# A change to a kernel

A Trainium2 kernel in raw Bass. Each change is traced through the code before it is run; then its result is given, and at the end why.

## The inputs

From the reference program:

~~~python
D_MODEL = 2048
BATCH = 1
SEQ = 128
DEPTH = 1
DEC_BATCH = 1
DEC_SEQ = 128
PAST_LEN = 128
GRID_W = 64
GLA_W = D_MODEL // 2
CONV_W = D_MODEL - GLA_W
GLA_HEADS = 4
DV_HEAD = GLA_W // GLA_HEADS
DK_HEAD = DV_HEAD // 2
GLA_DK = GLA_HEADS * DK_HEAD
GATE_RANK = 16
GATE_TAU = 16.0
CHUNK = 64
CONV_K = 31
N_EXPERTS = 16
N_GROUPS = 4
EXPERTS_PER_GROUP = N_EXPERTS // N_GROUPS
TOP_K = 2
MOE_FF = D_MODEL // 2
EXPERT_BLOCK = 128
DEEPNORM_ALPHA = (2 * DEPTH) ** 0.25
DEEPNORM_BETA = (8 * DEPTH) ** -0.25
EPS = 1e-5
V_START = 2 * GLA_DK
V_END = V_START + GLA_W
SPLIT_POINTS = (GLA_DK, 2 * GLA_DK, V_END, V_END + GLA_W, V_END + GLA_W + GATE_RANK, V_END + GLA_W + 2 * GATE_RANK)
IN_COLS = SPLIT_POINTS[-1] + 2 * CONV_W
kernel_name = 'hybrid_gla_conformer_moe_diffusion_step'
~~~

The reference program's inputs, by name, type and shape:

~~~text
x_prompt: float32 [1, 128, 2048]
x_sample: float32 [1, 128, 2048]
state_gla: float32 [1, 1, 2, 4, 128, 256]
c: float32 [1, 2048]
c_ctx: float32 [2048]
w_mod: float32 [1, 2048, 12288]
b_mod: float32 [1, 12288]
w_in: float32 [1, 2048, 5152]
w_gate_up: float32 [1, 2, 16, 512]
b_gate: float32 [1, 2, 512]
gla_norm_g: float32 [1, 1024]
w_dw: float32 [1, 31, 1024]
b_dw: float32 [1, 1024]
conv_ln_g: float32 [1, 1024]
conv_ln_b: float32 [1, 1024]
w_out: float32 [1, 2048, 2048]
ln1_g: float32 [1, 2048]
ln1_b: float32 [1, 2048]
ln2_g: float32 [1, 2048]
ln2_b: float32 [1, 2048]
w_router: float32 [2048, 16]
b_router: float32 [16]
w_e_gate: float32 [1, 16, 2048, 1024]
w_e_up: float32 [1, 16, 2048, 1024]
w_e_down: float32 [1, 16, 1024, 2048]
~~~

## The kernel

This version passes the check below. Parts that the changes do not touch are left out, as marked.

~~~python
from contextlib import ExitStack
import concourse.bass as bass
from concourse import mybir
ALU = mybir.AluOpType
ACT = mybir.ActivationFunctionType
F32 = mybir.dt.float32
I32 = mybir.dt.int32
U32 = mybir.dt.uint32
AX = mybir.AxisListType
P = 128
G = 2
D = 2048
KT = D // P
BANK = 512
NQ = D // BANK
HEADS, DK, DV = 4, 128, 256
HALF = 64
CAP = 128
ONE, TWO = 32, 64
CONV_W = 1024
CC = CONV_W // P
TAPS, PAD = 31, 15
RANK = 16
NE, NGRP, PER = 16, 4, 4
FF = 1024
FT = FF // P
EPS = 1e-5
ALPHA = 2.0 ** 0.25
TAU = 16.0
QSCALE = DK ** -0.5
SLOTS = 8
DEEP = 12
UNIT = 2048
SEG_UNITS = KT
PASS_UNITS = 8
PASSES_IN = 5
PASS_COL = (4128, 3104, 0, 1024, 2048)
Z_COL = 3072
ZPARTS = 3
GATE_BANKS = {1: (1, 2), 0: (2, 3)}
U_BANKS = (5, 6, 0, 5)
BACK_BANKS = ((6, 0), (1, 0))
SUM_BANK = 4
H2T_BANKS = (0, 1, 2, 5)
STEP_UNITS = 24
PRE_UNITS = 6 * SEG_UNITS + (PASSES_IN + 2) * PASS_UNITS
SEG5_DVE = 8
PE_UNITS = PRE_UNITS - SEG_UNITS - SEG5_DVE
MAX_EXTRA = G * P * 2 // (CAP + 1)
NSTEP = NE + MAX_EXTRA
C_ID, C_INCF, C_RESTF, C_INCB, C_RESTB, C_BEFORE, C_ONES, C_IOTA, C_SEL = [P * i for i in range(9)]
C_SUM = C_SEL + 8 * P
C_KEY = C_SUM + 2
C_J = C_KEY + 32
C_EXP = C_J + 16 * MAX_EXTRA
C_OFF = C_EXP + NSTEP + 1
C_END = C_OFF + NSTEP + 1
def hybrid_step(nc, x_prompt, x_sample, state_gla, c, c_ctx, w_mod, b_mod, w_in, w_gate_up, b_gate,
# ... lines 59 to 61 left out
    with ExitStack() as ctx:
        def sb(name, shape, dt=F32):
            return ctx.enter_context(nc.sbuf_tensor(name, shape, dt))
        scratch = nc.dram_tensor("rows_scratch", (4, G, D), F32).ap()
        def sem(name):
            return ctx.enter_context(nc.semaphore(name))
        ps = [ctx.enter_context(nc.psum_tensor(f"bank{i}", [P, BANK], F32)) for i in range(8)]
        ring = sb("ring", [P, SLOTS, UNIT])
        xres = sb("xres", [P, G, D])
        hT = sb("hT", [P, KT, G * P])
# ... lines 72 to 86 left out
        def part(t, at, *dims):
            n = 1
            for d in dims:
                n *= d
            v = t[:, at:at + n]
            if len(dims) == 2:
                return v.rearrange("p (a b) -> p a b", a=dims[0])
            if len(dims) == 3:
                return v.rearrange("p (a b c) -> p a b c", a=dims[0], b=dims[1])
            return v
# ... lines 97 to 99 left out
        tapT = part(late, UNIT + 1536, CC, 32)
# ... lines 101 to 108 left out
        wz = part(arena, 0, KT, 32)
        zT = part(arena, 2048, 256)
        wgu = part(arena, 5120, 2, BANK)
        taprow = part(arena, 4096, 1024)
        posb = part(arena, 6144, D)
        rows = arena[0:88, 8192:8192 + P]
# ... lines 115 to 125 left out
        UW = P + 2 * PAD
# ... lines 127 to 134 left out
        XT = part(work, 0, KT, CAP)
# ... lines 136 to 149 left out
        ident = const[:, C_ID:C_ID + P]
        incl = [const[:, C_INCF:C_INCF + P], const[:, C_INCB:C_INCB + P]]
        rest = [const[:, C_RESTF:C_RESTF + P], const[:, C_RESTB:C_RESTB + P]]
        before = const[:, C_BEFORE:C_BEFORE + P]
# ... lines 154 to 157 left out
        def buffer(sl):
            if sl < SLOTS:
                return ring[:, sl, :]
            if sl < SLOTS + 2:
                return hT[:, KT // 2 * (sl - SLOTS):KT // 2 * (sl - SLOTS + 1), :].rearrange("p k t -> p (k t)")
            return late[:, UNIT * (sl - SLOTS - 2):UNIT * (sl - SLOTS - 1)]
        slot = [sem(f"slot{i}") for i in range(DEEP)]
        used = sem("weights_used")
        s_zero = sem("zeroed")
        s_const, s_rows, s_tap, s_wz, s_wgu, s_s0, s_wr, s_bmod, s_ln, s_lnb, s_ln2 = [
            sem(n) for n in ("const_in", "rows_in", "taps_in", "wz_in", "wgu_in", "s0_in", "router_in",
                             "bmod_in", "ln1_in", "ln1_bcast_in", "ln2_bcast_in")]
# ... lines 170 to 173 left out
        rows_ps, tap_ps, cond_rdy, tap_rdy, xpos = [sem(n) for n in (
            "rows_ps", "tap_ps", "cond_ready", "tap_ready", "pos_added")]
        xT_ps, xT_ev, part_ev, col_ps, bcol_rdy, col_rdy, h_dve, h_act = [sem(n) for n in (
            "xT_ps", "xT_evacuated", "modpart_evacuated", "modcol_ps", "bcol_ready", "modcol_ready",
            "h1_prompt", "h1_sample")]
# ... lines 179 to 181 left out
        z_ps, z_ev, gate_ps, gate_out, gate_rdy = [sem(n) for n in (
            "z_ps", "z_evacuated", "gate_ps", "gate_out", "gate_ready")]
# ... lines 184 to 208 left out
        wmod2, win2, wout2 = w_mod[0], w_in[0], w_out[0]
        def pass_bank(p, i):
            return (4 * p + i) % 7
        def pass_end(p):
            return 2 * SEG_UNITS + PASS_UNITS * (1 + p) + (0, 0, 0, PASS_UNITS - 1, PASS_UNITS)[p]
        def seg_slice(q):
            return slice(32 * q, 32 * q + 32)
        def for_steps(eng, one, two, four):
# ... lines 217 to 230 left out
        def _(sp):
            n = 0
            by_pe, by_dve = [], []
            def unit(dst, src, dve_unit=False):
                nonlocal n
                if n >= SLOTS:
                    if n - SLOTS in by_dve:
                        sp.wait_ge(g1_acc, G * (by_dve.index(n - SLOTS) + 1))
                    else:
                        sp.wait_ge(used, by_pe.index(n - SLOTS) + 1)
                (by_dve if dve_unit else by_pe).append(n)
                sp.dma_start(dst, src).then_inc(slot[n % SLOTS], 16)
                n += 1
            def segment(s, kts=range(KT)):
                for kt in kts:
                    unit(ring[:, n % SLOTS, :], wmod2[kt * P:(kt + 1) * P, s * D:(s + 1) * D],
                         s == 2 or s == 5 and kt < SEG5_DVE)
            def first_mod(qb):
                for s in range(2):
                    for u in range(4):
                        unit(ring[:, n % SLOTS, :].rearrange("p (i n) -> p i n", i=4),
                             wmod2[u * 512:(u + 1) * 512, s * D + qb * BANK:s * D + (qb + 1) * BANK]
                             .rearrange("(i p) n -> p i n", i=4))
            def wide_pass(w, col, us=range(PASS_UNITS), seg=None, kt0=0):
                for i, u in enumerate(us):
                    unit(ring[:, n % SLOTS, :].rearrange("p (i n) -> p i n", i=2),
                         w[u * 256:(u + 1) * 256, col:col + 1024].rearrange("(i p) n -> p i n", i=2))
                    if seg is not None:
                        segment(seg, [kt0 + i])
            first_mod(0)
            for qb in range(1, NQ):
                first_mod(qb)
                wide_pass(win2, PASS_COL[0], (2 * qb - 2, 2 * qb - 1))
            wide_pass(win2, PASS_COL[0], (6, 7))
            for p in range(1, PASSES_IN):
                wide_pass(win2, PASS_COL[p], seg=(None, 2, 2, 3, None)[p], kt0=8 * ((p - 1) % 2))
            segment(3, range(8, KT))
            segment(4)
            wide_pass(wout2, 0, seg=5)
            wide_pass(wout2, 1024)
            segment(5, range(SEG5_DVE, KT))
            def expert(t, e, first=False):
                for i in range(STEP_UNITS):
# ... lines 274 to 282 left out
                    if first and i < SLOTS:
                        sp.wait_ge(used, PE_UNITS + i - SLOTS + 1)
                    elif first and i == SLOTS:
                        sp.wait_ge(lg_ps, 2)
                    elif first and i == SLOTS + 2:
                        sp.wait_ge(g2_row, 32)
                    elif not first or i >= DEEP:
                        sp.wait_ge(used, t * STEP_UNITS + (PE_UNITS + i - DEEP + 1))
                    sp.dma_start(dst, src).then_inc(slot[sl], 16)
            for t in range(NE):
# ... lines 293 to 300 left out
        def _(pool):
            for t in (condT[:, :, :], modrow[:, :, :], lnrow[:, :, :], wgu, uT):
                nc.gpsimd.memset(t, 0.0).then_inc(s_zero, 1)
            nc.gpsimd.memset(zT, 1.0).then_inc(s_zero, 1)
            def gates(g):
                for d in range(2):
                    pool.wait_ge(gate_out, 4 * (1 - g) + 2 * d + 2)
                    nc.gpsimd.tensor_tensor(gg[:, g, d, :], gg[:, g, d, :], grelu[:, d, :], ALU.add).then_inc(gate_rdy, 1)
            def add_segment(s):
                pool.wait_ge(seg_out, 1)
                nc.gpsimd.tensor_tensor(modrow[:, s - 2, :], modrow[:, s - 2, :], segrow, ALU.add).then_inc(seg_add, 1)
# ... lines 312 to 329 left out
        def _(act):
            n = 0
            def link(ins):
                nonlocal n
                n += 1
                ins.then_inc(ach, 1)
                act.wait_ge(ach, n)
            r128 = lambda a: a.rearrange("(k p) -> k p", p=P)
            act.dma_start(rows[0:16, :], r128(c_ctx)).then_inc(s_cond, 16)
            act.dma_start(rows[16:32, :], r128(c[0])).then_inc(s_cond, 16)
            act.dma_start(ident, table[:, C_ID:C_ID + P]).then_inc(s_ident, 16)
            act.wait_ge(s_cond, 32)
            nc.scalar.activation(rows[0:32, :], rows[0:32, :], ACT.Silu).then_inc(silu_c, 1)
            act.dma_start(xres[:, 0, :], x_prompt[0]).then_inc(s_x[0], 16)
            act.dma_start(rows[32:40, :], r128(gla_norm_g[0])).then_inc(s_rows, 16)
            act.dma_start(rows[40:48, :], r128(conv_ln_g[0])).then_inc(s_rows, 16)
            act.dma_start(rows[48:56, :], r128(conv_ln_b[0])).then_inc(s_rows, 16)
            act.dma_start(rows[56:88, :], r128(b_mod[0, 0:2 * D])).then_inc(s_rows, 16)
            act.dma_start(const[:, C_SUM:C_SUM + 2], table[:, C_SUM:C_SUM + 2]).then_inc(s_sum, 16)
            act.dma_start(xres[:, 1, :], x_sample[0]).then_inc(s_x[1], 16)
            act.dma_start(posb, pos).then_inc(s_x[1], 16)
            act.wait_ge(xT_ev, 8)
            for kt in range(KT):
                q, j = divmod(kt, NQ)
                act.wait_ge(col_rdy, q + 1)
                nc.scalar.activation(hT[:, kt, P:2 * P], hT[:, kt, P:2 * P], ACT.Identity,
                                     bias=modcol[:, 0, q, j, 1:2], scale=modcol[:, 1, q, j, 1:2]).then_inc(h_act, 1)
            act.dma_start(wz, win2[:, Z_COL:Z_COL + 32].rearrange("(k p) n -> p k n", p=P)).then_inc(s_wz, 16)
            act.dma_start(const[:, P:C_SEL], table[:, P:C_SEL]).then_inc(s_const, 16)
            act.dma_start(const[:, C_SUM + 2:C_END], table[:, C_SUM + 2:C_END]).then_inc(s_const, 16)
            act.dma_start(taprow[0:TAPS, :], w_dw[0]).then_inc(s_tap, 16)
            act.dma_start(taprow[TAPS:TAPS + 1, :], b_dw).then_inc(s_tap, 16)
            act.wait_ge(s_zero, 6)
            mod_rows = b_mod[0].rearrange("(s q j) -> q s j", q=NQ, j=BANK)
# ... lines 364 to 368 left out
            for d in range(2):
                for r in range(ZPARTS):
                    at = 32 * r + RANK * d
                    act.dma_start(wgu[at:at + RANK, d, :], w_gate_up[0, d]).then_inc(s_wgu, 16)
            act.dma_start(wgu[32 * ZPARTS:32 * ZPARTS + 1, :, :], b_gate).then_inc(s_wgu, 16)
            def evac(p, dst, func):
                act.wait_ge(used, pass_end(p))
                for g in range(G):
                    for hf in range(2):
                        nc.scalar.activation(dst[:, g, hf * BANK:(hf + 1) * BANK],
                                             ps[pass_bank(p, 2 * g + hf)][:, :], func).then_inc(ev[p], 1)
            evac(0, sig, ACT.Sigmoid)
            act.dma_start(s0, state_gla[0, 0].rearrange("d h k v -> k d h v")).then_inc(s_s0, 16)
            w_pairs = w_router.rearrange("(r p i) e -> p i r e", p=P, i=2)
            for i in range(2):
                act.dma_start(wr[:, 8 * i:8 * i + 8, :], w_pairs[:, i]).then_inc(s_wr, 16)
            act.dma_start(br[:, :], b_router.partition_broadcast(P)).then_inc(s_wr, 16)
            act.wait_ge(z_ps, 1)
            nc.scalar.copy(zT[0:32 * ZPARTS, :], ps[6][0:32 * ZPARTS, 0:256]).then_inc(z_ev, 1)
            def gates(g, banks):
                if g == 0:
                    act.wait_ge(gate_rdy, 2)
                for d in range(2):
                    dst = gg[:, g, d, :]
                    act.wait_ge(gate_ps, 2 * (1 - g) + d + 1)
                    nc.scalar.activation(grelu[:, d, :], ps[banks[d]][:, :], ACT.Relu, scale=-1.0).then_inc(gate_out, 1)
                    link(nc.scalar.activation(dst, ps[banks[d]][:, :], ACT.Abs))
                    link(nc.scalar.activation(dst, dst, ACT.Exp, scale=-1.0))
                    nc.scalar.activation(dst, dst, ACT.Ln, bias=ones[:, 0:1]).then_inc(gate_out, 1)
# ... lines 398 to 400 left out
            evac(3, vv, ACT.Copy)
            act.wait_ge(used, pass_end(3) + 1)
            nc.scalar.copy(segrow, ps[7][:, :]).then_inc(seg_out, 1)
            for g in range(G):
                act.wait_ge(back_var, g + 1)
# ... lines 406 to 409 left out
            def keep(place, signal):
                for g in range(G):
                    act.dma_start(scratch[place, g].rearrange("(q j) -> q j", q=NQ),
                                  modrow[g:97 + g:32, place, :]).then_inc(signal, 16)
            def broadcast(dst, place, signal):
                for g in range(G):
                    act.dma_start(dst[:, g, :], scratch[place, g].partition_broadcast(P)).then_inc(signal, 16)
            act.wait_ge(g1_add, 1)
            keep(0, g1_row)
            for gi, g in enumerate((1, 0)):
# ... lines 420 to 432 left out
                if g == 1:
                    for i in range(G * CC):
                        cg, cc = divmod(i, CC)
                        act.wait_ge(cT_ps, i // 4 + 1)
                        nc.scalar.activation(hT[:, CC + cc, cg * P:(cg + 1) * P], ps[1][:, (i % 4) * P:(i % 4 + 1) * P],
                                             ACT.Silu, bias=gcol[:, 2, cc:cc + 1], scale=gcol[:, 1, cc:cc + 1]).then_inc(cT_ev, 1)
                if g == 0:
                    for i in range(4):
# ... lines 441 to 463 left out
            for g in range(G):
# ... lines 465 to 471 left out
                act.wait_ge(lgT_ps, g + 1)
                nc.scalar.copy(lgT[:, g, :], ps[4][:, g * P:(g + 1) * P]).then_inc(lgT_rdy, 1)
            act.wait_ge(h2_rdy, 2)
            act.dma_start(lng, ln1_g[0].partition_broadcast(P)).then_inc(s_lnb, 16)
# ... lines 476 to 491 left out
            def up_done(t):
                act.wait_ge(used, t * STEP_UNITS + (PE_UNITS + 16))
            def down_done(t):
                act.wait_ge(used, t * STEP_UNITS + (PE_UNITS + 24))
            def one(t):
                up_done(t)
                nc.scalar.copy(hs[:, 0, :], ps[0][:, :]).then_inc(bk_a, 1)
                act.wait_ge(bk_hTp, t * 2 + 1)
                nc.scalar.activation(hs[:, 1, 0:256], ps[2][:, 0:256], ACT.Silu).then_inc(bk_a, 1)
            def two(t):
                up_done(t)
                nc.scalar.activation(hs[:, 0, :], ps[0][:, :], ACT.Silu).then_inc(bk_a, 2)
                down_done(t)
                nc.scalar.copy(yf[:, 0:BANK], ps[1][:, :]).then_inc(bk_y, 2)
            def four(t):
                up_done(t)
                for hf in range(2):
                    nc.scalar.activation(hs[:, hf, :], ps[hf][:, :], ACT.Silu).then_inc(bk_a, 1)
                down_done(t)
                for q in range(2):
                    nc.scalar.copy(yf[:, q * BANK:(q + 1) * BANK], ps[2 + q][:, :]).then_inc(bk_y, 1)
            for_steps(act, one, two, four)
            for g in range(G):
# ... lines 515 to 525 left out
        def _(pe):
# ... lines 527 to 529 left out
            def arrive():
                pe.wait_ge(slot[n % SLOTS], 16 * (n // SLOTS + 1))
            pe.wait_ge(s_ident, 16)
            pe.wait_ge(silu_c, 1)
            tr(ps[7][:, 0:32], rows[0:32, :], ident[0:32, 0:32]).then_inc(cond_ps, 1)
            def seg_units(bank, kts, first=0, end=KT):
                nonlocal n
                for kt in kts:
                    arrive()
                    for q in range(NQ):
                        last = mm(ps[bank][seg_slice(q), :], condT[:, kt, :],
                                  ring[:, n % SLOTS, q * BANK:(q + 1) * BANK], start=(kt == first), stop=(kt == end - 1))
                    last.then_inc(used, 1)
                    n += 1
            def skip_unit():
                nonlocal n
                n += 1
            def first_mod(qb):
                nonlocal n
                for s in range(2):
                    if qb:
                        pe.wait_ge(part_ev, 2 * qb - 1 + s)
                    elif s:
                        x_transposed(0)
                    for u in range(4):
                        arrive()
                        for i in range(4):
                            last = mm(ps[4 + s][seg_slice(i), :], condT[:, 4 * u + i, :],
                                      ring[:, n % SLOTS, i * BANK:(i + 1) * BANK], start=(u == 0), stop=(u == 3))
                        last.then_inc(used, 1)
                        n += 1
            def x_transposed(g):
                if g == 0:
                    pe.wait_ge(s_x[0], 16)
                else:
                    pe.wait_ge(xpos, 1)
                for b in range(4):
                    if g:
                        pe.wait_ge(xT_ev, b + 1)
                    for i in range(4):
                        kt = 4 * b + i
                        last = tr(ps[b][:, i * P:(i + 1) * P], xres[:, g, kt * P:(kt + 1) * P], ident)
                    last.then_inc(xT_ps, 1)
            def mod_columns(qb):
                if qb:
                    pe.wait_ge(col_rdy, qb)
                for s in range(2):
                    pe.wait_ge(part_ev, 2 * qb + s + 1)
                    for j in range(NQ):
                        c0 = 8 * s + 2 * j
                        last = mm(ps[6][:, c0:c0 + 2], modpart[:, s, j * P:(j + 1) * P], const[:, C_SUM:C_SUM + 2],
                                  start=True, stop=True)
                last.then_inc(col_ps, 1)
            def wide_pass(bank, us=range(PASS_UNITS), before=None, after=None):
                nonlocal n
                for u in us:
                    arrive()
                    for i in range(2):
                        kt = 2 * u + i
                        for k in range(4):
                            if before and kt == 0:
                                before(k)
                            g, hf = divmod(k, 2)
                            last = mm(ps[bank[k]][:, :], hT[:, kt, g * P:(g + 1) * P],
                                      ring[:, n % SLOTS, i * 1024 + hf * BANK:i * 1024 + (hf + 1) * BANK],
                                      start=(kt == 0), stop=(kt == KT - 1))
                    last.then_inc(used, 1)
                    n += 1
                    if after:
                        after(u)
            pe.wait_ge(cond_rdy, 1)
            first_mod(0)
            x_transposed(1)
            pe.wait_ge(s_rows, 64)
            tr(ps[6][:, 0:88], rows[:, :], ident[0:88, 0:88]).then_inc(rows_ps, 1)
            pe.wait_ge(s_sum, 16)
            pe.wait_ge(bcol_rdy, 1)
            mod_columns(0)
            bank0 = [pass_bank(0, i) for i in range(4)]
            pe.wait_ge(xT_ev, 8)
            for qb in range(NQ):
                if qb < NQ - 1:
                    first_mod(qb + 1)
                pe.wait_ge(h_dve, 4 * qb + 4)
                pe.wait_ge(h_act, 4 * qb + 4)
                wide_pass(bank0, (2 * qb, 2 * qb + 1))
                if qb < NQ - 1:
                    mod_columns(qb + 1)
            pe.wait_ge(s_tap, 32)
            for cc in range(CC):
                last = tr(ps[7][:, cc * 32:cc * 32 + 32], taprow[0:32, cc * P:(cc + 1) * P], ident[0:32, 0:32])
            last.then_inc(tap_ps, 1)
            pe.wait_ge(s_const, 32)
            pe.wait_ge(s_wz, 16)
            pe.wait_ge(col_rdy, NQ)
            for kt in range(KT):
                last = mm(ps[6][seg_slice(kt % ZPARTS), 0:256], wz[:, kt, :], hT[:, kt, :], start=(kt < ZPARTS), stop=(kt >= KT - ZPARTS))
            last.then_inc(z_ps, 1)
            def gates(g, banks):
                for d in range(2):
                    mm(ps[banks[d]][:, :], zT[:, g * P:(g + 1) * P], wgu[:, d, :], start=True, stop=True).then_inc(gate_ps, 1)
            def u_transposed():
                pe.wait_ge(ev[1], 4)
                for i in range(G * CC):
                    g, cc = divmod(i, CC)
                    b = i // 4
                    if i == 12:
                        pe.wait_ge(uT_ev, 1)
                    last = tr(ps[U_BANKS[b]][:, (i % 4) * P:(i % 4 + 1) * P], uu[:, g, cc * P:(cc + 1) * P], ident)
                    if i % 4 == 3:
                        last.then_inc(uT_ps, 1)
            for p in range(1, PASSES_IN):
                def free_bank(k):
                    if p == 1 and k == 0:
                        pe.wait_ge(part_ev, 8)
                    if p == 1 and k == 2:
                        pe.wait_ge(z_ev, 1)
                    if p >= 2 and k == 0:
                        pe.wait_ge(ev[p - 2], 4)
                    if p == 2 and k == 0:
                        pe.wait_ge(gate_out, 4)
                    if p == 3 and k == 0:
                        pe.wait_ge(uT_ev, 4)
                    if p == 4 and k == 0:
                        pe.wait_ge(gate_out, 8)
                    if p == 4 and k == 2:
                        pe.wait_ge(g1_add, 1)
                    if k == 3:
                        pe.wait_ge(ev[p - 1], 1)
                def after(u):
                    s = 2 + (p - 1) // 2
                    if u == 0 and p == 3:
                        pe.wait_ge(tap_rdy, 2)
                    if p == 3:
                        seg_units(7, [u], end=8)
                    elif p < 3:
                        skip_unit()
                    if p == 3 and u == 4:
                        pe.wait_ge(g1_acc, G * SEG_UNITS)
                        pe.wait_ge(col_one, 1)
                        for g in range(G):
                            for q in range(NQ):
                                last = mm(ps[SUM_BANK][seg_slice(q), :], rt[:, g, :], segacc[:, g, q * BANK:(q + 1) * BANK],
                                          start=(g == 0), stop=(g == 1))
                        last.then_inc(g1_ps, 1)
                    if p == 1 and u == 2:
                        pe.wait_ge(ev[0], 4)
                        pe.wait_ge(z_ev, 1)
                        pe.wait_ge(s_wgu, 16 * (2 * ZPARTS + 1))
                        gates(1, GATE_BANKS[1])
                    if p == 2 and u == 1:
                        u_transposed()
                    if p == 4 and u in (4, 7):
                        g = (u - 4) // 3
                        if g == 0:
                            pe.wait_ge(ev[3], 4)
                            pe.wait_ge(conv_c, TAPS * CC)
                        else:
                            pe.wait_ge(back_ev, 1)
                        for cc in range(CC):
                            last = tr(ps[BACK_BANKS[g][cc // 4]][:, (cc % 4) * P:(cc % 4 + 1) * P], convacc[:, cc, g, :], ident)
                        last.then_inc(back_ps, 1)
                    if p == 3 and u == 1:
                        pe.wait_ge(ev[2], 4)
                        gates(0, GATE_BANKS[0])
# ... lines 695 to 714 left out
            def kv(g, chunk, signal):
                for h in range(HEADS):
                    for d in range(2):
                        r = slice(HALF * chunk[d], HALF * chunk[d] + HALF)
                        last = mm(ps[4 + 2 * d + h // 2][:, (h % 2) * DV:(h % 2 + 1) * DV],
                                  kdec[r, d, h * P:(h + 1) * P], vv[r, g, h * DV:(h + 1) * DV], start=True, stop=True)
                        if h % 2:
                            last.then_inc(signal, 1)
            def scores(gi, g):
                pe.wait_ge(a_rdy, 8 * (gi + 1))
                for d in range(2):
                    for h in range(HEADS):
                        last = mm(ps[2 + d][:, h * P:(h + 1) * P], kTt[:, d, h, :], qTt[:, d, h, :],
                                  start=True, stop=True)
                    last.then_inc(at_ps, 1)
                kv(g, (0, 1), kv_ps)
            def outputs(gi, g):
                pe.wait_ge(at_ev, 2 * (gi + 1))
                pe.wait_ge(kv_ev, 8 if gi == 0 else 12)
                if g == 1:
                    pe.wait_ge(s_s0, 16)
# ... lines 736 to 749 left out
            def conv_transposed(i):
                g = i // 2
                if i:
                    pe.wait_ge(cT_ev, 4 * i)
                for k in range(4):
                    cc = 4 * (i % 2) + k
                    last = tr(ps[1][:, k * P:(k + 1) * P], cn[:, g, cc * P:(cc + 1) * P], ident)
                last.then_inc(cT_ps, 1)
# ... lines 758 to 786 left out
            def h2_transposed(g):
                pe.wait_ge(h2_rdy, g + 1)
                for b in range(4):
                    if g:
                        pe.wait_ge((h2T_v, h2T_s)[b % 2], b // 2 + 1)
                    for i in range(4):
                        kt = 4 * b + i
                        last = tr(ps[H2T_BANKS[b]][:, i * P:(i + 1) * P], h2[:, g, kt * P:(kt + 1) * P], ident)
                    last.then_inc(h2T_ps, 1)
            def logits(g):
                if g == 0:
                    pe.wait_ge(s_wr, 48)
                pe.wait_ge(h2T_v, 2 * (g + 1))
                pe.wait_ge(h2T_s, 2 * (g + 1))
                for kt in range(KT):
                    last = mm(ps[4][seg_slice(kt % NQ), g * P:(g + 1) * P], wr_pairs[:, kt * NE:(kt + 2) * NE],
                              hT[:, kt, g * P:(g + 1) * P], start=(kt < NQ), stop=(kt >= KT - NQ))
                last.then_inc(lgT_ps, 1)
            def logits_folded(g):
                pe.wait_ge(quarters_rdy, 1)
                pe.wait_ge(lgT_rdy, g + 1)
                mm(ps[4][:, G * P + g * NE:G * P + (g + 1) * NE], lgT[:, g, :], quarters[:, :],
                   start=True, stop=True).then_inc(lg_ps, 1)
# ... lines 810 to 848 left out
            def unit_in(t, i):
                sl = i % DEEP
                pe.wait_ge(slot[sl], t * 32 + 16 * ((PRE_UNITS // SLOTS if sl < SLOTS else 0) + i // DEEP + 1))
            def gather_half(t, half):
                for kt in range(8 * half, 8 * half + 8):
                    for g in range(G):
                        last = mm(ps[4 + kt // 4][:, (kt % 4) * P:(kt % 4 + 1) * P],
                                  h2[:, g, kt * P:(kt + 1) * P], sel[:, g, :], start=(g == 0), stop=(g == 1))
                    if kt % 4 == 3:
                        last.then_inc(st_gath, 1)
            def up(t, rows, place):
                pe.wait_ge(st_xv, t * 4 + 4)
                for i in range(16):
# ... lines 862 to 871 left out
                    for k in range(2):
                        kt = 8 * k + i // 2
                        for hf in range(2):
                            bank, at, chains = place(i % 2, k, hf)
                            last = mm(ps[bank][at:at + rows, :], XT[:, kt, 0:rows],
                                      buffer(i % DEEP)[:, k * 1024 + hf * BANK:k * 1024 + (hf + 1) * BANK],
                                      start=(i < 2 and k < chains), stop=(i >= 14 and k >= 2 - chains))
                    last.then_inc(used, 1)
                pe.wait_ge(st_sel, t + 2)
            def down(t, rows, weights, place):
                pe.wait_ge(bk_hT, t * 2 + 2)
                for i in range(FT):
                    unit_in(t, 16 + i)
                    for q in range(NQ):
                        bank, at = place(q)
                        last = mm(ps[bank][at:at + rows, :], weights(i),
                                  buffer((16 + i) % DEEP)[:, q * BANK:(q + 1) * BANK],
                                  start=(i == 0), stop=(i == FT - 1))
                    last.then_inc(used, 1)
            def one(t):
                up(t, ONE, lambda s, k, hf: (s, 64 * k + 32 * hf, 2))
# ... lines 893 to 952 left out
        def _(dve):
            n = 0
            v = nc.vector
            def link(ins):
                nonlocal n
                n += 1
                ins.then_inc(dch, 1)
                dve.wait_ge(dch, n)
            link(v.memset(small[:, 63:64], EPS))
            dve.wait_ge(s_zero, 1)
            dve.wait_ge(cond_ps, 1)
            v.tensor_copy(condT[:, :, 0:2].rearrange("p k c -> p c k"),
                          ps[7][:, 0:32].rearrange("p (c k) -> p c k", c=2)).then_inc(cond_rdy, 1)
            def part_out(qb, s):
                dve.wait_ge(used, (10 * qb - 2 if qb else 0) + 4 * (s + 1))
                v.tensor_copy(modpart[:, s, :], ps[4 + s][:, :]).then_inc(part_ev, 1)
            def parts_out(qb):
                dve.wait_ge(col_ps, qb)
                for s in range(2):
                    part_out(qb, s)
            def x_out(g):
                if g:
                    dve.wait_ge(s_x[1], 32)
                    v.tensor_tensor(xres[:, 1, :], xres[:, 1, :], posb, ALU.add).then_inc(xpos, 1)
                for b in range(4):
                    dve.wait_ge(xT_ps, 4 * g + b + 1)
                    v.tensor_copy(hT[:, 4 * b:4 * b + 4, g * P:(g + 1) * P],
                                  ps[b][:, :].rearrange("p (k t) -> p k t", k=4)).then_inc(xT_ev, 1)
            part_out(0, 0)
            x_out(0)
            part_out(0, 1)
            x_out(1)
            dve.wait_ge(rows_ps, 1)
            v.tensor_copy(gcol[:, :, :], ps[6][:, 32:56].rearrange("p (a c) -> p a c", a=3)).then_inc(tap_rdy, 1)
            v.tensor_copy(bcol[:, 0], ps[6][:, 56:72].rearrange("p (a c) -> p a c", a=NQ))
            v.tensor_scalar(bcol[:, 1], ps[6][:, 72:88].rearrange("p (a c) -> p a c", a=NQ),
                            1.0, None, ALU.add).then_inc(bcol_rdy, 1)
            dve.wait_ge(bcol_rdy, 1)
            dve.wait_ge(xT_ev, 8)
            for qb in range(NQ):
                if qb:
                    parts_out(qb)
                dve.wait_ge(col_ps, qb + 1)
                v.tensor_tensor(modcol[:, :, qb], ps[6][:, 0:16].rearrange("p (s j c) -> p s j c", s=2, j=NQ),
                                bcol[:, :, qb].unsqueeze(3).broadcast_to([P, 2, NQ, G]), ALU.add).then_inc(col_rdy, 1)
                dve.wait_ge(col_rdy, qb + 1)
                for j in range(NQ):
                    kt = NQ * qb + j
                    v.tensor_scalar(hT[:, kt, 0:P], hT[:, kt, 0:P], modcol[:, 1, qb, j, 0:1], modcol[:, 0, qb, j, 0:1],
                                    ALU.mult, ALU.add).then_inc(h_dve, 1)
            link(v.memset(rt[:, 0:2, :], 0.0))
            link(v.memset(rt[:, 0, 0:1], 1.0))
            v.memset(rt[:, 1, 1:2], 1.0).then_inc(col_one, 1)
            dve.wait_ge(s_ident, 16)
            v.tensor_reduce(quarters[:, :], ident.rearrange("p (q r) -> p r q", q=NQ)[:, NE:2 * NE, :], AX.X, ALU.add).then_inc(quarters_rdy, 1)
            made = 0
            def seg_product(kt, first=2 * SEG_UNITS + PASS_UNITS, acc=segacc):
                nonlocal made
                unit = first + 2 * kt + 1
                dve.wait_ge(slot[unit % SLOTS], 16 * (unit // SLOTS + 1))
                w = ring[:, unit % SLOTS, :]
                for g in range(G):
                    if kt == 0:
                        last = v.tensor_scalar(acc[:, g, :], w, condT[:, kt, g:g + 1], None, ALU.mult)
                    else:
                        dve.wait_ge(g1_acc, made - 1)
                        last = v.scalar_tensor_tensor(acc[:, g, :], w, condT[:, kt, g:g + 1], acc[:, g, :],
                                                      ALU.mult, ALU.add)
                    last.then_inc(g1_acc, 1)
                    made += 1
            for kt in range(8):
                seg_product(kt)
            dve.wait_ge(tap_ps, 1)
            v.tensor_copy(tapT[:, :, :], ps[7][:, 0:256].rearrange("p (c k) -> p c k", c=CC)).then_inc(tap_rdy, 1)
            dve.wait_ge(used, pass_end(1))
            dve.wait_ge(xpos, 1)
            for i in range(4):
                g, hf = divmod(i, 2)
                dve.wait_ge(ev[0], i + 1)
                cs = slice(hf * BANK, (hf + 1) * BANK)
                v.tensor_tensor(uu[:, g, cs], ps[pass_bank(1, i)][:, :], sig[:, g, cs], ALU.mult).then_inc(ev[1], 1)
            seg_product(8)
            seg_product(9)
            for i in range(4):
                g = i // 2
                dve.wait_ge(uT_ps, i + 1)
                v.tensor_copy(uT[:, 4 * (i % 2):4 * (i % 2) + 4, g, PAD:PAD + P],
                              ps[U_BANKS[i]][:, :].rearrange("p (c t) -> p c t", c=4)).then_inc(uT_ev, 1)
            dve.wait_ge(uT_ev, 4)
            done = 0
            for c0 in range(0, CC, 2):
                for k in range(TAPS):
                    for cc in (c0, c0 + 1):
                        src = uT[:, cc, :, k:k + P]
                        if k == 0:
                            last = v.tensor_scalar(convacc[:, cc], src, tapT[:, cc, 0:1], tapT[:, cc, TAPS:TAPS + 1],
                                                   ALU.mult, ALU.add)
                        else:
                            dve.wait_ge(conv_c, done - 1)
# ... lines 1052 to 1073 left out
            def segment_in(s, bank, units):
                dve.wait_ge(used, units)
                v.tensor_tensor(modrow[:, s - 2, :], ps[bank][:, :], modrow[:, s - 2, :], ALU.add).then_inc(seg_dve, 1)
            def gla(gi, g):
# ... lines 1078 to 1141 left out
            def pairs(row):
                return row.rearrange("p (m i) -> p i m", i=2)
            def halves(row):
                return row.rearrange("p (i m) -> p i m", i=2)
            def evacuate(p, g):
                nonlocal n
                for hf in range(2):
                    q = 2 * p + hf
                    cs = slice(q * BANK, (q + 1) * BANK)
                    ins = v.tensor_tensor(g1b[:, g, cs], ps[4 * p + 2 * g + hf][:, :], g1b[:, g, cs], ALU.mult)
                    ins.then_inc(m_ev, 1)
                    dve.wait_ge(m_ev, 4 * p + 2 * g + hf + 1)
                    link(v.scalar_tensor_tensor(xres[:, g, cs], xres[:, g, cs], ALPHA, g1b[:, g, cs], ALU.mult, ALU.add))
                    v.bn_stats(stats[:, g, q, :], xres[:, g, cs]).then_inc(dch, 1)
                    n += 1
            dve.wait_ge(used, PE_UNITS - (SEG_UNITS - SEG5_DVE) - PASS_UNITS)
            evacuate(0, 0)
            evacuate(0, 1)
            for g in range(G):
                if g == 0:
                    dve.wait_ge(half_out, 1)
                else:
                    dve.wait_ge(used, PE_UNITS - (SEG_UNITS - SEG5_DVE))
                evacuate(1, g)
                dve.wait_ge(dch, n)
# ... lines 1167 to 1208 left out
            def best(src, mx, key, hot):
                link(v.tensor_reduce(mx, src, AX.X, ALU.max))
                link(v.tensor_tensor(key, src, b4(mx), ALU.is_equal))
                link(v.tensor_tensor(key, key, key4[:, 0:4 * mx.shape[1]].rearrange("p (a b) -> p a b", b=PER), ALU.mult))
                link(v.tensor_reduce(f8(3)[:, 0:mx.shape[1]], key, AX.X, ALU.max))
                link(v.tensor_tensor(hot, key, b4(f8(3)[:, 0:mx.shape[1]]), ALU.is_equal))
# ... lines 1215 to 1237 left out
            def prefix(a, b, width):
                sh = 1
                while sh < width:
                    link(v.tensor_copy(rt[:, b, 0:sh], rt[:, a, 0:sh]))
                    link(v.tensor_tensor(rt[:, b, sh:width], rt[:, a, sh:width], rt[:, a, 0:width - sh], ALU.add))
                    a, b, sh = b, a, 2 * sh
                return a
# ... lines 1245 to 1250 left out
            def extra_steps():
                link(v.tensor_scalar(ov, cnt, CAP + 0.5, None, ALU.is_gt))
                link(v.tensor_copy(rt[:, 11, 0:NE], ov))
                cum = rt[:, prefix(11, 12, NE), 0:NE]
                link(v.tensor_tensor(ex(0), jn(cum), jrow, ALU.is_le))
                link(v.tensor_reduce(exs(1), ex(0), AX.X, ALU.add))
                link(v.tensor_scalar(steps[:, 0, NE:NSTEP], exs(1), NE - 1.0, None, ALU.min))
                v.tensor_scalar(steps[:, 3, NE:NSTEP], exs(1), NE - 0.5, None, ALU.is_lt).then_inc(tab_rdy, 1)
            def select(t, e, place):
                for g in range(G):
                    v.tensor_scalar(sel[:, g, :], place, rt[:, 7, bass.ds(e + g * NE, 1)], None, ALU.is_equal)
                for g in range(G):
                    last = v.tensor_scalar(wsel[:, g, :], place, rt[:, 7, bass.ds(e + g * NE, 1)],
                                           rt[:, 5, bass.ds(e + g * NE, 1)], ALU.is_equal, ALU.mult)
                last.then_inc(st_sel, 1)
            def select_next(t):
                e = dve.value_load(steps[0:1, 0, bass.ds(t, 1)], min_val=0, max_val=NE - 1)
                at = dve.value_load(steps[0:1, 2, bass.ds(t, 1)], min_val=0, max_val=3 * P)
                select(t, e, places[:, bass.ds(at, P)])
            def gathered(t, half):
                for i in range(2 * half, 2 * half + 2):
                    dve.wait_ge(st_gath, t * 4 + (i + 1))
                    v.tensor_copy(XT[:, 4 * i:4 * i + 4, :],
                                  ps[4 + i][:, :].rearrange("p (k s) -> p k s", k=4)).then_inc(st_xv, 1)
            def weights_next(t):
                dve.wait_ge(st_wTp, t + 1)
                v.tensor_copy(wselT, ps[4][:, 0:256].rearrange("p (g t) -> p g t", g=G)).then_inc(st_wN, 1)
                select_next(t + 1)
            def add(t):
                for j in range(8):
                    g, q = divmod(j, 4)
                    cs = slice(q * BANK, (q + 1) * BANK)
                    dve.wait_ge(st_cmb, t * 8 + (j + 1))
                    v.tensor_tensor(xres[:, g, cs], ps[j][:, :], xres[:, g, cs], ALU.add).then_inc(st_add, 1)
# ... lines 1285 to 1315 left out
            def two(t):
                weights_next(t)
                dve.wait_ge(bk_a, t * 2 + 2)
                v.tensor_tensor(hh[:, 0, :], hs[:, 0, :], ps[1][:, :], ALU.mult).then_inc(bk_v, 2)
                gathered(t + 1, 0)
                dve.wait_ge(bk_hTp, t * 2 + 2)
                v.tensor_copy(hT8[:, 0:4, :], ps[2][:, :].rearrange("p (c s) -> p c s", c=4)).then_inc(bk_hT, 2)
                gathered(t + 1, 1)
                dve.wait_ge(used, t * STEP_UNITS + (PE_UNITS + 24))
                v.tensor_copy(yf[:, BANK:2 * BANK], ps[3][:, :]).then_inc(bk_y, 2)
                gain_add(t)
# ... lines 1327 to 1365 left out
_INS = ['x_prompt', 'x_sample', 'state_gla', 'c', 'c_ctx', 'w_mod', 'b_mod', 'w_in', 'w_gate_up', 'b_gate',
        'gla_norm_g', 'w_dw', 'b_dw', 'conv_ln_g', 'conv_ln_b', 'w_out', 'ln1_g', 'ln1_b', 'ln2_g', 'ln2_b',
        'w_router', 'b_router', 'w_e_gate', 'w_e_up', 'w_e_down']
_OUTS = [((1, 128, 2048), 'float32'), ((1, 128, 2048), 'float32'), ((1, 1, 2, 4, 128, 256), 'float32')]
def _constants():
# ... lines 1371 to 1386 left out
    t[:, C_KEY:C_KEY + 32] = np.tile([4, 3, 2, 1], 8)
# ... lines 1388 to 1398 left out
def kernel(**inputs):
# ... lines 1400 to 1406 left out
    for name, a in [(n, inputs[n]) for n in _INS] + [("table", table), ("pos", pos)]:
        a = _np.ascontiguousarray(a)
        arrays[f"in_{name}_dram"] = a
        args.append(nc.dram_tensor(f"in_{name}_dram", a.shape, _mybir.dt.from_np(a.dtype), kind="ExternalInput").ap())
    for i, (shape, dtype) in enumerate(_OUTS):
        dt = _mybir.dt.from_np(_np.dtype(dtype))
        args.append(nc.dram_tensor(f"out_{i}_dram", shape, dt, kind="ExternalOutput").ap())
# ... lines 1414 to 1417 left out
~~~

## The check

Each version is built for the chip and then run in the instruction-level simulator with its race detector on. The run must end, and the outputs must be finite and agree with the reference within bounds. A version can fail by a data race, a semaphore race, a deadlock, NaN or inf, wrong values, a read of memory that it has not written, or a refusal by the build. The simulator fills memory that was never written with NaN and refuses most reads of bytes that still belong to an earlier tile.

## Change 1, to the kernel above

~~~diff
--- before.py
+++ after.py
@@ -257,11 +257,10 @@
                          w[u * 256:(u + 1) * 256, col:col + 1024].rearrange("(i p) n -> p i n", i=2))
                     if seg is not None:
                         segment(seg, [kt0 + i])
-            first_mod(0)
-            for qb in range(1, NQ):
+            for qb in range(NQ):
                 first_mod(qb)
-                wide_pass(win2, PASS_COL[0], (2 * qb - 2, 2 * qb - 1))
-            wide_pass(win2, PASS_COL[0], (6, 7))
+                wide_pass(win2, PASS_COL[0], (2 * qb - 1, 2 * qb) if qb else (0,))
+            wide_pass(win2, PASS_COL[0], (7,))
             for p in range(1, PASSES_IN):
                 wide_pass(win2, PASS_COL[p], seg=(None, 2, 2, 3, None)[p], kt0=8 * ((p - 1) % 2))
             segment(3, range(8, KT))
@@ -384,7 +383,7 @@
                 act.dma_start(wr[:, 8 * i:8 * i + 8, :], w_pairs[:, i]).then_inc(s_wr, 16)
             act.dma_start(br[:, :], b_router.partition_broadcast(P)).then_inc(s_wr, 16)
             act.wait_ge(z_ps, 1)
-            nc.scalar.copy(zT[0:32 * ZPARTS, :], ps[6][0:32 * ZPARTS, 0:256]).then_inc(z_ev, 1)
+            nc.scalar.copy(zT[0:32 * ZPARTS, :], ps[7][0:32 * ZPARTS, 256:512]).then_inc(z_ev, 1)
             def gates(g, banks):
                 if g == 0:
                     act.wait_ge(gate_rdy, 2)
@@ -558,6 +557,10 @@
                                       ring[:, n % SLOTS, i * BANK:(i + 1) * BANK], start=(u == 0), stop=(u == 3))
                         last.then_inc(used, 1)
                         n += 1
+                        if qb == 0 and s == 1 and u == 2:
+                            x_transposed(1)
+                            pe.wait_ge(s_rows, 64)
+                            tr(ps[6][:, 0:88], rows[:, :], ident[0:88, 0:88]).then_inc(rows_ps, 1)
             def x_transposed(g):
                 if g == 0:
                     pe.wait_ge(s_x[0], 16)
@@ -599,32 +602,31 @@
                         after(u)
             pe.wait_ge(cond_rdy, 1)
             first_mod(0)
-            x_transposed(1)
-            pe.wait_ge(s_rows, 64)
-            tr(ps[6][:, 0:88], rows[:, :], ident[0:88, 0:88]).then_inc(rows_ps, 1)
             pe.wait_ge(s_sum, 16)
             pe.wait_ge(bcol_rdy, 1)
             mod_columns(0)
             bank0 = [pass_bank(0, i) for i in range(4)]
             pe.wait_ge(xT_ev, 8)
             for qb in range(NQ):
+                pe.wait_ge(h_dve, 4 * qb + 4)
+                pe.wait_ge(h_act, 4 * qb + 4)
+                wide_pass(bank0, (2 * qb,))
                 if qb < NQ - 1:
                     first_mod(qb + 1)
-                pe.wait_ge(h_dve, 4 * qb + 4)
-                pe.wait_ge(h_act, 4 * qb + 4)
-                wide_pass(bank0, (2 * qb, 2 * qb + 1))
-                if qb < NQ - 1:
                     mod_columns(qb + 1)
-            pe.wait_ge(s_tap, 32)
-            for cc in range(CC):
-                last = tr(ps[7][:, cc * 32:cc * 32 + 32], taprow[0:32, cc * P:(cc + 1) * P], ident[0:32, 0:32])
-            last.then_inc(tap_ps, 1)
-            pe.wait_ge(s_const, 32)
-            pe.wait_ge(s_wz, 16)
-            pe.wait_ge(col_rdy, NQ)
-            for kt in range(KT):
-                last = mm(ps[6][seg_slice(kt % ZPARTS), 0:256], wz[:, kt, :], hT[:, kt, :], start=(kt < ZPARTS), stop=(kt >= KT - ZPARTS))
-            last.then_inc(z_ps, 1)
+                wide_pass(bank0, (2 * qb + 1,))
+            def taps_transposed():
+                pe.wait_ge(s_tap, 32)
+                for cc in range(CC):
+                    last = tr(ps[7][:, cc * 32:cc * 32 + 32], taprow[0:32, cc * P:(cc + 1) * P], ident[0:32, 0:32])
+                last.then_inc(tap_ps, 1)
+            def z_product():
+                pe.wait_ge(s_const, 32)
+                pe.wait_ge(s_wz, 16)
+                for kt in range(KT):
+                    last = mm(ps[7][seg_slice(kt % ZPARTS), 256:512], wz[:, kt, :], hT[:, kt, :],
+                              start=(kt < ZPARTS), stop=(kt >= KT - ZPARTS))
+                last.then_inc(z_ps, 1)
             def gates(g, banks):
                 for d in range(2):
                     mm(ps[banks[d]][:, :], zT[:, g * P:(g + 1) * P], wgu[:, d, :], start=True, stop=True).then_inc(gate_ps, 1)
@@ -642,8 +644,6 @@
                 def free_bank(k):
                     if p == 1 and k == 0:
                         pe.wait_ge(part_ev, 8)
-                    if p == 1 and k == 2:
-                        pe.wait_ge(z_ev, 1)
                     if p >= 2 and k == 0:
                         pe.wait_ge(ev[p - 2], 4)
                     if p == 2 and k == 0:
@@ -672,7 +672,11 @@
                                 last = mm(ps[SUM_BANK][seg_slice(q), :], rt[:, g, :], segacc[:, g, q * BANK:(q + 1) * BANK],
                                           start=(g == 0), stop=(g == 1))
                         last.then_inc(g1_ps, 1)
-                    if p == 1 and u == 2:
+                    if p == 1 and u == 3:
+                        taps_transposed()
+                    if p == 1 and u == 4:
+                        z_product()
+                    if p == 1 and u == 5:
                         pe.wait_ge(ev[0], 4)
                         pe.wait_ge(z_ev, 1)
                         pe.wait_ge(s_wgu, 16 * (2 * ZPARTS + 1))
@@ -964,7 +968,7 @@
             v.tensor_copy(condT[:, :, 0:2].rearrange("p k c -> p c k"),
                           ps[7][:, 0:32].rearrange("p (c k) -> p c k", c=2)).then_inc(cond_rdy, 1)
             def part_out(qb, s):
-                dve.wait_ge(used, (10 * qb - 2 if qb else 0) + 4 * (s + 1))
+                dve.wait_ge(used, (10 * qb - 1 if qb else 0) + 4 * (s + 1))
                 v.tensor_copy(modpart[:, s, :], ps[4 + s][:, :]).then_inc(part_ev, 1)
             def parts_out(qb):
                 dve.wait_ge(col_ps, qb)
@@ -980,13 +984,13 @@
                                   ps[b][:, :].rearrange("p (k t) -> p k t", k=4)).then_inc(xT_ev, 1)
             part_out(0, 0)
             x_out(0)
-            part_out(0, 1)
             x_out(1)
             dve.wait_ge(rows_ps, 1)
             v.tensor_copy(gcol[:, :, :], ps[6][:, 32:56].rearrange("p (a c) -> p a c", a=3)).then_inc(tap_rdy, 1)
             v.tensor_copy(bcol[:, 0], ps[6][:, 56:72].rearrange("p (a c) -> p a c", a=NQ))
             v.tensor_scalar(bcol[:, 1], ps[6][:, 72:88].rearrange("p (a c) -> p a c", a=NQ),
                             1.0, None, ALU.add).then_inc(bcol_rdy, 1)
+            part_out(0, 1)
             dve.wait_ge(bcol_rdy, 1)
             dve.wait_ge(xT_ev, 8)
             for qb in range(NQ):
~~~

### Trace

1. The hunks in order.
- Sync queue, pass 0: order becomes fm0, u0, fm1, u1, u2, fm2, u3, u4, fm3, u5, u6, u7. It touches `ring` and `slot`.
- ACT: `zT` is copied from `ps[7][0:96, 256:512]`, formerly from `ps[6]`.
- PE `first_mod`: at qb 0, s 1, u 2, `x_transposed(1)` and the transpose of `rows` are issued there. Banks 0 to 3 and 6; `xT_ps`, `rows_ps`.
- PE main loop: the two wide units are split around `first_mod(qb+1)` and `mod_columns(qb+1)`. Taps and z become functions, and z writes `ps[7]`.
- `free_bank`: the `z_ev` wait for p 1, k 2 is removed.
- `after`, p 1: taps at u 3, z at u 4, gates at u 5.
- DVE: the `used` threshold changes from 10qb-2 to 10qb-1, and `part_out(0, 1)` moves behind `bcol`.

2. Does PE consume units in the order they are loaded? PE runs fm0; qb 0: u0, fm1, u1; qb 1: u2, fm2, u3; qb 2: u4, fm3, u5; qb 3: u6, u7. That equals the sync order. The total is 32 + 8 = 40, so `pass_end(0)` = 40 and `first=2 * SEG_UNITS + PASS_UNITS` = 40 still name the right units.

3. `used` values: fm0 ends at 8 and u0 at 9. The halves of fm1 end at 13 and 17, those of fm2 at 23 and 27, those of fm3 at 33 and 37. `10 * qb - 1 + 4 * (s + 1)` gives 13/17, 23/27, 33/37. For qb 0 it gives 4 and 8. All are exact.

4. Can the start-up deadlock? PE passes fm0 s 0, then `x_transposed(0)`, then three units of s 1, then waits `xpos`. DVE has done `part_out(0, 0)` (used 4), then `x_out(0)`, and then raises `xpos` once `s_x[1]` reaches 32. ACT issues those DMAs before its wait on `xT_ev`. PE's waits `xT_ev >= b + 1` are met by `x_out(0)`. The rows transpose follows `s_rows` 64, also issued early by ACT. DVE then takes `rows_ps`, and `part_out(0, 1)` waits used 8, which the fourth unit of s 1 gives. The old order, with `part_out(0, 1)` ahead of `x_out(1)`, would have blocked here, and the move removes that. No cycle.

5. Does splitting the open group in bank 5 harm it? The inserted transposes write banks 0 to 3 and 6, and a start flag clears only its own bank, so bank 5's sum survives. `first_mod(1)` rewrites bank 4 after `part_ev >= 1` and bank 5 after `part_ev >= 2`. `mod_columns(0)` reads `modpart` s 1 after `part_ev >= 2`. `ps[6]` is rewritten only after `bcol_rdy`.

6. Loop trips. At qb 0, u0 reads kt 0 and 1 after `h_dve >= 4` and `h_act >= 4`. `mod_columns(1)` waits `col_rdy >= 1` and `part_ev` 3 and 4; DVE reaches these through `col_ps >= 1` and used 13/17. At qb 1, u2 covers kt 4 and 5 after both counts reach 8. At qb 3, u6 and u7 cover kt 12 to 15 after 16. Banks 0 to 3 stay in one group each, opened at kt 0.

7. Waits removed. `col_rdy >= NQ` went from before z, yet `h_dve >= 16` is raised by DVE after its fourth `col_rdy`, and z reads `hT` after that. Pass 1 writes bank (4+2)%7 = 6; the last reader of bank 6 is now the fourth modcol add, closed by the same `h_dve`. The z data has left bank 6, so dropping the `z_ev` wait at k 2 is consistent.

8. Later reads of `wz` and `taprow`: could another buffer overwrite them first? The aliases in the arena are partly left out. ACT's `evac(0)`, the `s0`, `wr` and `br` loads and DVE's segment products were already unordered with z and taps. DVE writes `uu` only after `tap_ps` and `used >= 48`, which is after u 7 of pass 1 and so after z. ACT writes `grelu` and `gg` after `z_ps`. This closes.

9. Can pass 1 hang? ACT waits `z_ps`, given after u 4. PE up to there needs `ev[0]`, which ACT gives earlier, plus `s_tap`, `s_const`, `s_wz`, issued earlier. DVE waits `tap_ps` after segment product 7, on unit 55. Unit 54 needs unit 46 (u 3) consumed; unit 55 needs unit 47 released by DVE. No circle. Gates at u 5 wait for `ev[0]` 4, `z_ev` and `s_wgu`; pass 2 banks 1 and 2 still wait `gate_out` 4.

10. Bank 7 now holds both taps and z. The writers and readers are:
- PE u 3: transposes to `ps[7][:, 0:256]`, then `tap_ps`.
- DVE: `dve.wait_ge(tap_ps, 1)`, then `tensor_copy(tapT..., ps[7][:, 0:256]...)`, then `tap_rdy`.
- PE u 4: `mm(ps[7][seg_slice(kt % ZPARTS), 256:512], ...)`.
- ACT: reads `ps[7][0:96, 256:512]` after `z_ps`.

Is DVE's read ordered with PE's z writes? `z_product` waits only `s_const` and `s_wz`. PE waits `tap_rdy` 2 first at p 3, u 0. So nothing makes z wait for the tap copy.

11. Could the opposite order hold, z before the copy? DVE gets there after product 7, on unit 55. The chain behind unit 55 reaches back to `used` for unit 46, u 3, raised before the taps are transposed. z follows unit 48. Neither `z_ps` nor `used` for 48 is in the chain of units 54 and 55. `tap_ps` is raised before z. So the pair is unordered both ways.

12. Does it matter, when columns 0:256 and 256:512 are disjoint? The Trainium skill's page on PSUM states that a TensorE write and a VectorE read in one bank × quadrant collide even at disjoint columns, and that guarding goes by bank × quadrant. Quadrants 0 to 2 are shared here. The same page counts two readers too, and ACT's `zT` copy against DVE's tap copy is also unordered. In the former code the taps had bank 7 and z had bank 6. A start flag clears only bits, so the tap data itself is not lost.

13. In likely timing DVE reaches the copy late, since eight products stand ahead of it, so actual overlap may be rare. A detector that judges by semaphores and by bank would still report the pair; one that compares only bytes would not.

14. Weighing: unit order, thresholds, start-up, `hT`, banks 4 to 6 and the gates all close. The one fault left is bank 7, where PE's z matmuls and DVE's tap copy have no ordering, with the ACT and DVE readers behind them. The forecast is a data race by bank conflict; the doubt is whether disjoint columns are reported.

Verdict before the run: it fails with a data race (chance of passing: 36 in 100).

### Result

The version failed with a data race.

~~~text
PsumBankConflict: PSUM bank conflict (core 0): DVE READ(bank7) and the earlier PE WRITE(bank7) both use PSUM bank 7, partitions 0-31, and nothing orders them: the earlier instruction is PE instruction #322 and engine DVE is only synchronized with PE instructions through #298.
Prior Instruction I-2112 :  PE Matmult out=[dt.float32@bank7_set+256:[[512, 32], [1, 256]]] in=[dt.float32@hT_set+3840:[[4096, 128], [1, 256]], dt.float32@arena_set+480:[[10240, 128], [1, 32]]] start_tensor_calc=False stop_tensor_calc=True tile_size=(128, 32) tile_position=(0, 0)  update:S[z_ps]++1
Current Instruction I-3899 : DVE TensorCopy wait:S[tap_ps]>=1 out=[dt.float32@late_set+3584:[[4096, 128], [1, 256]]] in=[dt.float32@bank7_set:[[512, 128], [1, 256]]]  update:S[tap_ready]++1
~~~

## Trying a fix

Step 10 found it: PE #322, the kt 15 matmul of `z_product` (`hT_set+3840`), writes bank 7 while DVE I-3899 copies the taps, synchronized only through PE #298. The repair must order z after that copy; bank 7 can stay if `z_product` waits `tap_rdy` 2.

~~~diff
--- before.py
+++ after.py
@@ -622,4 +622,5 @@
                 last.then_inc(tap_ps, 1)
             def z_product():
+                pe.wait_ge(tap_rdy, 2)
                 pe.wait_ge(s_const, 32)
                 pe.wait_ge(s_wz, 16)
~~~

`tap_rdy` reaches 2 only with the tap copy, so PE's z writes follow it, and ACT's read follows through `z_ps`. The new risk is a cycle. DVE reaches the copy after unit 55; loading units 54 and 55 needs unit 46, consumed at u 3, and unit 47, released by DVE. PE waits only after u 4, with the taps already transposed, so nothing closes a circle. Aliases in left-out lines remain a small doubt. Chance of passing: 90 in 100.

The patched version passed the check.

The run confirms that one wait cures the fault, with the z move and the pass order kept; the patched version was not run on a chip. PE's z at u 4 gives up any overlap with the DVE products still ahead of the tap copy, and the units behind z wait too. The word "must" in the try is too strong: a DVE wait for `z_ev` before the tap copy would order the pair, and the two readers, the other way round, which is untested. Copying the taps after fewer products would not mend the fault by itself, because nothing would yet order z and the copy. The doubt about left-out aliases raised no report in this run.

## Why change 1 failed

The rule comes from the message and the Trainium skill's page on PSUM: two engines in one bank × quadrant must be ordered, even on disjoint columns. In the original kernel the two banks, 7 for taps and 6 for z, kept PE's z writes away from the tap copy. A chip would be harmed if the two overlap: the page gives error 1004 and wrong data for the reader. How often they would overlap is not run.

The trace in hindsight. The forecast was right. Steps 10 to 12 decided it. Recounted: product 7 uses unit 40 + 14 + 1 = 55, unit 54 waits for unit 46 (u 3), and z follows unit 48, so neither side orders the other. The `used` thresholds 13/17, 23/27 and 33/37 hold. Step 13's doubt is settled: the checker does report disjoint columns. Step 12's second pair, the `zT` copy on ACT against the DVE tap copy, is ordered in the patched version, since `z_ps` now follows the tap copy. Step 8 says too much of the segment products: in the former code only products 0 to 3 were unordered with z and the taps. Products 4 to 7 read units loaded behind unit 48, whose load waits for unit 40, and PE used that one after z. They write the same `segacc` as product 0, so the step's conclusion stands. Step 8 also rested on arena aliases that are partly left out; the patched version keeps z and the taps inside pass 1 and passed.

To carry over. When a change moves a matmul output into free columns of a PSUM bank that another engine still has to read, look for an order between that read and the new writes, either the read finished before the first write or the last write finished before the read, because separate columns of one bank × quadrant do not separate the accesses.
